# A change to a kernel

A Trainium2 kernel in Tile for eight cores. Each change is traced through the code before it is run; then its result is given, and at the end why.

## The inputs

From the reference program:

~~~python
D_MODEL = 1024
BATCH = 1
SEQ = 256
DEPTH = 1
HEAD_DIM = 64
BRANCH_HEADS = 6
BRANCH_WIDTH = BRANCH_HEADS * HEAD_DIM
N_BRANCH = 5
MOBA_BLOCK = 256
MOBA_TOPK = 3
MOBA_QCHUNK = 64
DILATED_GROUPS = ((128, 1), (512, 4), (2048, 16))
N_DIL_GROUPS = 3
BAND = 128
FOX_BLOCK = 128
GDN_CHUNK = 64
CONV_K = 4
MEM_LEN = 256
MEM_HEADS = 4
MEM_HEAD_DIM = BRANCH_WIDTH // MEM_HEADS
A_QKV = 3 * BRANCH_WIDTH
B_QK = 2 * N_DIL_GROUPS * BRANCH_WIDTH
B_V = BRANCH_WIDTH
C_QKV = 3 * BRANCH_WIDTH
C_F = BRANCH_HEADS
D_QKV = 3 * BRANCH_WIDTH
D_BETA = BRANCH_HEADS
D_DECAY = BRANCH_HEADS
E_Q = BRANCH_WIDTH
Z_W = N_BRANCH * BRANCH_WIDTH
MERGE_W = N_BRANCH * D_MODEL
IN_SPLIT_SIZES = (A_QKV, B_QK, B_V, C_QKV, C_F, D_QKV, D_BETA, D_DECAY, E_Q, Z_W, MERGE_W)
D_IN = A_QKV + B_QK + B_V + C_QKV + C_F + D_QKV + D_BETA + D_DECAY + E_Q + Z_W + MERGE_W
DEEPNORM_ALPHA = (2 * DEPTH) ** 0.25
DEEPNORM_BETA = (8 * DEPTH) ** -0.25
NEG = -1e30
LN_EPS = 1e-5
RMS_EPS = 1e-6
def setup_float32(seed: int = 0) -> dict:
    key = jax.random.key(0)
    ks = jax.random.split(key, 16)
    nrm = jax.random.normal
    x = nrm(ks[0], (BATCH, SEQ, D_MODEL), jnp.float32)
    mem = nrm(ks[1], (BATCH, MEM_LEN, D_MODEL), jnp.float32)
    mem_ln_g = 1.0 + 0.02 * nrm(ks[2], (D_MODEL,), jnp.float32)
    mem_ln_b = 0.02 * nrm(ks[3], (D_MODEL,), jnp.float32)
    w_in = nrm(ks[4], (DEPTH, D_MODEL, D_IN), jnp.float32) * D_MODEL ** -0.5
    b_in = 0.02 * nrm(ks[5], (DEPTH, D_IN), jnp.float32)
    conv_w = nrm(ks[6], (DEPTH, CONV_K, D_QKV), jnp.float32) * CONV_K ** -0.5
    a_log = jnp.log(jax.random.uniform(ks[7], (DEPTH, BRANCH_HEADS), jnp.float32, 1.0, 16.0))
    dt = jnp.exp(jax.random.uniform(ks[8], (DEPTH, BRANCH_HEADS), jnp.float32, np.log(1e-3), np.log(1e-1)))
    dt_bias = dt + jnp.log(-jnp.expm1(-dt))
    gdn_norm_w = 1.0 + 0.02 * nrm(ks[9], (DEPTH, HEAD_DIM), jnp.float32)
    w_mem_kv = nrm(ks[10], (DEPTH, D_MODEL, 2 * BRANCH_WIDTH), jnp.float32) * D_MODEL ** -0.5
    w_branch = nrm(ks[11], (DEPTH, N_BRANCH, BRANCH_WIDTH, D_MODEL), jnp.float32) * (BRANCH_WIDTH ** -0.5 * DEEPNORM_BETA)
    w_out = nrm(ks[12], (DEPTH, D_MODEL, D_MODEL), jnp.float32) * (D_MODEL ** -0.5 * DEEPNORM_BETA)
    ln_g = 1.0 + 0.02 * nrm(ks[13], (DEPTH, D_MODEL), jnp.float32)
    ln_b = 0.02 * nrm(ks[14], (DEPTH, D_MODEL), jnp.float32)
    return {'x': x, 'mem': mem, 'mem_ln_g': mem_ln_g, 'mem_ln_b': mem_ln_b, 'w_in': w_in, 'b_in': b_in, 'conv_w': conv_w, 'a_log': a_log, 'dt_bias': dt_bias, 'gdn_norm_w': gdn_norm_w, 'w_mem_kv': w_mem_kv, 'w_branch': w_branch, 'w_out': w_out, 'ln_g': ln_g, 'ln_b': ln_b}
def setup_float32(seed=0):
    import zlib
    import numpy as np
    out = dict(_drawn_inputs(seed))
    spreads = {}
    factors = {'mem': 5.7,
     'mem_ln_g': 8.0,
     'mem_ln_b': 24.464,
     'b_in': 8.0,
     'a_log': 2.93,
     'gdn_norm_w': 64.0,
     'w_mem_kv': 5.579,
     'ln_g': 7.523,
     'ln_b': 7.871}
    for name, (base, spread) in spreads.items():
        noise = np.random.default_rng([zlib.crc32(name.encode()), seed]).standard_normal(out[name].shape)
        drawn = base * np.exp(spread * noise) if base else spread * noise
        out[name] = jnp.asarray(drawn.astype(out[name].dtype))
    for name, factor in factors.items():
        out[name] = (out[name] * factor).astype(out[name].dtype)
    return out
def setup_inputs():
    return {k: jnp.asarray(v).astype(jnp.bfloat16) for k, v in setup_float32(0).items()}
~~~

## The kernel

This version passes the check below. Parts that the changes do not touch are left out, as marked.

~~~python
import contextlib
import numpy as np
import ml_dtypes
import concourse.bass as bass
from concourse import mybir
BF = mybir.dt.bfloat16
F16 = mybir.dt.float16
F32 = mybir.dt.float32
AF = mybir.ActivationFunctionType
ALU = mybir.AluOpType
AX = mybir.AxisListType
ET = mybir.EngineType
NEGM = -1e30
ALPHA = 2.0 ** 0.25
GROUPS = [list(range(8))]
ALL = ("core_a", "core_b", "hbm")
OFF_D = 4998
OFF_SM2 = 6150
OFF_EQ = 6162
OFF_Z = 6546
OFF_M = 8466
def input_shard_spec():
    return {"mem": (None, ALL, None), "w_branch": (None, None, None, ALL), "w_out": (None, ALL, None)}
# ... lines 24 to 40 left out
def kernel(tc, ins, outs, dbg=None):
    nc = tc.nc
    out = outs[0]
    V, A, P, T, SP = nc.vector, nc.scalar, nc.gpsimd, nc.tensor, nc.sync
# ... lines 45 to 51 left out
    with contextlib.ExitStack() as es:
# ... lines 53 to 57 left out
        def sb(shape, dt, name):
            return pool.tile(shape, dt, name=name)
        def psP(shape, dt=F32):
            return pP.tile(shape, dt, name="psP", tag="P")
        def psS(shape, dt=F32):
            return pS.tile(shape, dt, name="psS", tag="S")
        def psD(shape, dt=F32):
            return pD.tile(shape, dt, name="psD", tag="D")
        queued = []
        gate = []
        def last_of(engine):
            return next(i.name for i in reversed(list(nc.cur_bb.bb.instructions)) if i.engine == engine)
        def load(out, in_, window=5):
            ins_ = SP.dma_start(out=out, in_=in_).ins
            if gate:
                tc.add_manual_dep(ins_, gate.pop(), mybir.DependencyInfo(mybir.DependencyClass.Sync, mybir.DependencyReason.DATA), reason="load gate")
            if len(queued) >= window:
                tc.add_manual_dep(ins_, queued[-window], mybir.DependencyInfo(mybir.DependencyClass.Sync, mybir.DependencyReason.DATA), reason="load window")
            queued.append(ins_.name)
# ... lines 77 to 80 left out
        A.dma_start(out=x_t[1][:], in_=xv[:, 1])
        memr = sb([128, 256], BF, "memr")
        A.dma_start(out=memr[:], in_=ins["mem"][0].rearrange("s (q f) -> (s q) f", q=4))
        grp = sb([128, 128], F32, "grp")
        brow = sb([1, 36], BF, "brow")
        P.dma_start(out=brow[:, 0:24].rearrange("a (u c) -> a u c", u=2), in_=b_row[:, 4992:4992 + 2 * 1158].rearrange("a (u c) -> a u c", u=2)[:, :, 0:12])
        P.dma_start(out=brow[:, 24:30], in_=ins["a_log"][:, :])
        P.dma_start(out=brow[:, 30:36], in_=ins["dt_bias"][:, :])
        P.dma_start(out=grp[:], in_=tg_d[:, :])
# ... lines 90 to 96 left out
        P.affine_select(out=ident[:], in_=ident[:], pattern=[[-1, 128]], compare_op=ALU.is_equal, fill=0.0, base=0, channel_multiplier=1)
# ... lines 98 to 106 left out
        U = sb([128, 4, 128], F32, "U")
# ... lines 108 to 111 left out
        P.dma_start(out=cwr[0:4].rearrange("j (f c) -> j f c", f=3),
                    in_=ins["conv_w"][0].rearrange("j (f c) -> j f c", f=3)[:, :, ds(hd * 64, 64)])
        P.dma_start(out=cwr[4:5].rearrange("j (f c) -> j f c", f=3),
                    in_=b_row[:, OFF_D:OFF_D + 1152].rearrange("j (f c) -> j f c", f=3)[:, :, ds(hd * 64, 64)])
        P.dma_start(out=rowm[0:8], in_=ins["mem_ln_g"][:].rearrange("(k p) -> k p", p=128))
        P.dma_start(out=rowm[8:16], in_=ins["mem_ln_b"][:].rearrange("(k p) -> k p", p=128))
        P.affine_select(out=U[:, 0:2], in_=U[:, 0:2], pattern=[[0, 2], [1, 128]], compare_op=ALU.is_ge, fill=0.0, base=0, channel_multiplier=-1)
# ... lines 119 to 129 left out
        load(out=wf[1][:], in_=w_in[:, :, ds(o_up, 384)])
        bzr = sb([2, 128], BF, "bzr")
        def pool_rows():
            P.dma_start(out=rows[0:5], in_=b_row[0, OFF_M:OFF_M + 5120].rearrange("(n c) -> n c", n=5)[:, ds(pid * 128, 128)])
            P.dma_start(out=rows[5:7, 0:96], in_=b_row[0, OFF_EQ:OFF_EQ + 3840].rearrange("(n c) -> n c", n=2)[:, ds(he * 96, 96)])
            P.dma_start(out=bzr[0:1, 0:64], in_=b_row[:, OFF_D:OFF_D + 384][:, ds(hd * 64, 64)])
            P.dma_start(out=bzr[0:1, 64:128], in_=b_row[:, OFF_Z + 1152:OFF_Z + 1536][:, ds(hd * 64, 64)])
            P.dma_start(out=bzr[1:2, 0:64], in_=ins["gdn_norm_w"][:, :])
            P.dma_start(out=bzr[1:2, 64:128], in_=ins["gdn_norm_w"][:, :])
        wqz = sb([128, 8, 128], BF, "wqz")
        load(out=wqz[:, :, 0:64], in_=w_in[:, :, OFF_D:OFF_D + 384][:, :, ds(hd * 64, 64)])
        load(out=wqz[:, :, 64:128], in_=w_in[:, :, OFF_Z + 1152:OFF_Z + 1536][:, :, ds(hd * 64, 64)])
        tb_s = sb([128, 768], BF, "tb_s")
        load(out=tb_s[:], in_=tb_d[:, :])
        catd, catp = tb_s[:, 0:384], tb_s[:, 384:768]
        wkvm = ins["w_mem_kv"][0].rearrange("(k p) c -> p k c", p=128)
        wE = [sb([128, 8, 96], BF, f"wE{i}") for i in range(4)]
        load(out=wE[2][:], in_=wkvm[:, :, 0:384][:, :, ds(he * 96, 96)])
        wM = [sb([128, 8, 128], BF, f"wM{n}") for n in range(5)]
        def load_m(n):
            load(out=wM[n][:], in_=w_in[:, :, OFF_M + 1024 * n:OFF_M + 1024 * n + 1024][:, :, ds(pid * 128, 128)])
        wbrE = sb([96, 4, 128], BF, "wbrE")
        wbr = sb([96, 4, 4, 128], BF, "wbr")
        wout = sb([128, 1024], BF, "wout")
        xr = sb([128, 256], BF, "xr")
        lng = sb([128, 2, 256], BF, "lng")
        ones = sb([128, 256], BF, "ones")
        V.memset(ones[:], 1.0)
        hk = sb([128, 259], BF, "hk")
        V.memset(hk[:, 0:3], 0.0)
        hq = sb([64, 259], BF, "hq")
        V.memset(hq[:, 0:3], 0.0)
        Fs = sb([128, 8, 256], BF, "Fs")
        V.memset(Fs[:, 6:8], 0.0)
        mhalf = sb([128, 2], F32, "mhalf")
        V.memset(mhalf[:], -0.5)
        phalf = sb([128, 2], F32, "phalf")
        V.memset(phalf[:], 0.5)
        Fr = sb([128, 8, 256], BF, "Fr")
        memg = sb([128, 8, 8, 32], F16, "memg")
        mems = sb([128, 8, 32], F16, "mems")
        oS = sb([128, 3, 256], BF, "oS")
        ogA = sb([128, 4, 2, 256], BF, "ogA")
        ogB = sb([128, 4, 256], BF, "ogB")
        oEs = sb([96, 128], BF, "oEs")
        oER = sb([96, 8, 128], BF, "oER")
        oDs = sb([64, 256], BF, "oDs")
        ogD = sb([128, 4, 256], BF, "ogD")
        Oe = [sb([128, 1024], BF, f"Oe{t}") for t in range(2)]
        Zr = sb([128, 8, 256], BF, "Zr")
        fin = sb([128, 256], BF, "fin")
        finR = sb([128, 8, 256], BF, "finR")
        cc = es.enter_context(tc.collective(
            replica_groups=GROUPS,
            shared_outs=[Fr[:], memg[:], ogA[:], ogB[:], oER[:], ogD[:], Zr[0:64], Zr[64:128], finR[:]],
            sems=9))
        sF, sMm, sO, sO2, sE, sD, sZ0, sZ1, sFin = cc.sems
        mst = sb([128, 2], F32, "mst")
        mag = sb([128, 4], F32, "mag")
        mn = sb([128, 256], F16, "mn")
        colm = sb([128, 16], F32, "colm")
        def dummies(n):
            pwarm = psD([128, 256])
            for _ in range(n):
                T.matmul(pwarm[:], lhsT=warm[:, 0:128], rhs=warm[:], start=True, stop=True)
        mjunk = sb([128, 256], BF, "mjunk")
        V.tensor_reduce(out=mst[:, 0:1], in_=memr[:], axis=AX.X, op=ALU.add)
        V.scalar_tensor_tensor(out=mjunk[:], in0=memr[:], scalar=1.0, in1=memr[:], op0=ALU.mult, op1=ALU.mult, accum_out=mst[:, 1:2])
        dummies(14)
        xT = sb([128, 8, 256], BF, "xT")
        for t in range(2):
            px = [psP([128, 4, 128], BF), psS([128, 4, 128], BF)]
            for k in range(8):
                T.transpose(px[k // 4][:, k % 4, :], x_t[t][:, 128 * k:128 * k + 128], ident[:])
            V.tensor_copy(out=xT[:, 0:4, 128 * t:128 * t + 128], in_=px[0][:])
            A.copy(out=xT[:, 4:8, 128 * t:128 * t + 128], in_=px[1][:])
        dummies(6)
        pool_rows()
        Um = sb([128, 2, 128], F32, "Um")
        P.tensor_copy(out=Um[:, 0], in_=U[:, 0])
        P.tensor_scalar(out=Um[:, 1], in0=U[:, 0], scalar1=-1.0, scalar2=None, op0=ALU.add)
        identh = sb([128, 128], F16, "identh")
        V.tensor_copy(out=identh[:], in_=ident[:])
        def mem_stats():
            pms = psD([128, 2])
            T.matmul(pms[:], lhsT=grp[:], rhs=mst[:], start=True, stop=True)
            V.tensor_copy(out=mag[:, 0:2], in_=pms[:])
            V.tensor_tensor(out=mag[:, 2:3], in0=mag[:, 0:1], in1=mag[:, 0:1], op=ALU.mult)
            V.scalar_tensor_tensor(out=mag[:, 3:4], in0=mag[:, 1:2], scalar=1e-5, in1=mag[:, 2:3], op0=ALU.add, op1=ALU.subtract)
            P.tensor_tensor(out=mag[:, 3:4], in0=mag[:, 3:4], in1=mhalf[:, 0:1], op=ALU.pow)
        def mem_norm():
            V.tensor_scalar(out=mn[:], in0=memr[:], scalar1=mag[:, 0:1], scalar2=mag[:, 3:4], op0=ALU.subtract, op1=ALU.mult)
            pcm = psD([128, 16])
            T.matmul(pcm[:], lhsT=rowm[:], rhs=ident[0:16, 0:16], start=True, stop=True)
            V.tensor_copy(out=colm[:], in_=pcm[:])
            pmt = psD([128, 2, 128], F16)
            for t in range(2):
                T.transpose(pmt[:, t, :], mn[:, 128 * t:128 * t + 128], identh[:])
            mt = sb([128, 8, 32], F32, "mt")
            def kqs(ap):
                return ap.rearrange("p (q t) -> p t q", t=2).unsqueeze(3).to_broadcast([128, 2, 4, 32])
            V.tensor_tensor(out=mt[:].rearrange("p (q t) s -> p t q s", t=2), in0=pmt[:].rearrange("p t (s q) -> p t q s", q=4), in1=kqs(colm[:, 0:8]), op=ALU.mult)
            P.tensor_tensor(out=mems[:], in0=mt[:], in1=colm[:, 8:16].unsqueeze(2).to_broadcast([128, 8, 32]), op=ALU.add)
            cc.remote_dma_broadcast_einops(memg[:], mems[:], remote_sem=sMm, repeat="R p k s -> S p R k s")
            cc.wait_inc(sMm, 16, acquire=[memg[:]])
        cwT = sb([128, 2, 5], F32, "cwT")
        col = sb([128, 7], F32, "col")
        colf = sb([128, 6], F32, "colf")
        colz = sb([128, 2], F32, "colz")
        G = sb([128, 2, 2], F32, "G")
        Et = sb([128, 384], F32, "Et")
        def pair():
            return psD([128, 2, 128]), psD([128, 2, 128])
        def split_copy(dst, src):
            A.copy(out=dst[:, 0:2], in_=src[0][:])
            V.tensor_copy(out=dst[:, 2:4], in_=src[1][:])
        def gdn():
# ... lines 247 to 258 left out
            V.scalar_tensor_tensor(out=W2[:], in0=S4[:, :, 0:4:2], scalar=-1.0, in1=S4[:, :, 0:4:2], op0=ALU.mult, op1=ALU.max)
            A.activation(out=W2[:], in_=W2[:], func=AF.Exp, scale=-1.0)
            A.activation(out=W2[:], in_=W2[:], func=AF.Ln, bias=1.0)
            R2 = sb([128, 2, 2], F32, "R2")
            V.tensor_scalar(out=R2[:, :, 0], in0=S4[:, :, 0], scalar1=-1.0, scalar2=0.0, op0=ALU.mult, op1=ALU.max)
            V.tensor_scalar(out=R2[:, :, 1], in0=S4[:, :, 2], scalar1=0.0, scalar2=None, op0=ALU.max)
            ea = sb([128, 2, 2], F32, "ea")
            A.activation(out=ea[:, :, 0], in_=S4[:, :, 3], func=AF.Exp)
            A.activation(out=ea[:, :, 1], in_=S4[:, :, 1], func=AF.Exp, scale=-1.0)
            A.preload_act_table_set("exp_and_others")
            pcw = psD([128, 2, 5])
# ... lines 270 to 296 left out
            thD = sb([128, 256], F32, "thD")
            A.activation(out=thD[:], in_=pcv[:], func=AF.Tanh, scale=0.5)
            ngc = sb([128, 3], F32, "ngc")
            V.tensor_scalar(out=ngc[:, 0:2], in0=pg[:, 0:2], scalar1=-1.0, scalar2=None, op0=ALU.mult)
            V.tensor_tensor(out=ngc[:, 2:3], in0=pg[:, 2:3], in1=ngc[:, 0:1], op=ALU.add)
            A.activation(out=Et[:, 0:128], in_=pE[:, 0:128], func=AF.Exp, bias=ngc[:, 0:1])
            A.activation(out=Et[:, 128:256], in_=pE[:, 128:256], func=AF.Exp, bias=ngc[:, 2:3])
            A.activation(out=Et[:, 256:384], in_=pE[:, 256:384], func=AF.Exp, bias=ngc[:, 1:2])
            beta = sb([128, 2], F32, "beta")
            V.tensor_scalar(out=beta[:], in0=ea[:, :, 1], scalar1=1.0, scalar2=None, op0=ALU.add)
# ... lines 307 to 332 left out
            NT = sb([128, 384], BF, "NT")
# ... lines 334 to 336 left out
            def bc2(m):
                return m.unsqueeze(1).to_broadcast([128, 2, 128])
            NN = sb([128, 4, 128], BF, "NN")
# ... lines 340 to 343 left out
            for t in range(2):
                T.transpose(pn[:, t, :], NN[:, 2 + t, :], ident[:])
            A.copy(out=NN[:, 0:2, :], in_=pn[:])
            P1 = sb([128, 4, 128], BF, "P1")
            for l in range(3):
                P.tensor_tensor(out=Bt[:, l], in0=NTd, in1=bc2(lvm[l]), op=ALU.mult)
            yield
            def square(N_, name):
                p = pair()
                for h in range(2):
                    for t in range(2):
                        T.matmul(p[h][:, t, :], lhsT=N_[:, 2 - 2 * h + t, :], rhs=N_[:, 2 * h + t, :], start=True, stop=True)
                d = sb([128, 4, 128], BF, name)
                yield
                split_copy(d, p)
                return d
            def prod(Pm, N_, name):
                p = pair()
                T.matmul(p[0][:], lhsT=ident[:], rhs=Pm[:, 0:2], start=True, stop=False)
                for t in range(2):
                    T.matmul(p[0][:, t, :], lhsT=Pm[:, 2 + t, :], rhs=N_[:, t, :], start=False, stop=(t == 1))
                for t in range(2):
                    T.matmul(p[1][:, t, :], lhsT=N_[:, t, :], rhs=Pm[:, 2 + t, :], start=True, stop=True)
                d = sb([128, 4, 128], BF, name)
                yield
                A.copy(out=d[:, 0:2], in_=p[0][:])
                V.tensor_tensor(out=d[:, 2:4], in0=p[1][:], in1=Pm[:, 2:4], op=ALU.add)
                return d
# ... lines 372 to 386 left out
            except StopIteration as e_:
                P4 = e_.value
            N8 = sb([128, 2, 128], BF, "N8")
            A.copy(out=N8[:], in_=p8[:])
            yield
            X = yield from prod(P4, N8, "X16")
            yield
            for l in range(3):
                py = [psD([128, 128]), psD([128, 128])]
                Y = sb([128, 2, 128], BF, f"Y{l}")
                for t in range(2):
                    T.matmul(py[t][:], lhsT=Bt[:, l, t, :], rhs=X[:, t, :], start=True, stop=True)
                yield
                A.copy(out=Y[:, 0], in_=py[0][:])
                V.tensor_copy(out=Y[:, 1], in_=py[1][:])
                yield
                Xn = sb([128, 4, 128], BF, f"X{l}")
                if l < 2:
# ... lines 405 to 410 left out
                    yield
                    A.copy(out=Xn[:, 0:2], in_=pz[0][:])
                    V.tensor_tensor(out=Xn[:, 2:4], in0=pz[1][:], in1=X[:, 2:4], op=ALU.add)
                else:
# ... lines 415 to 418 left out
                    yield
                    A.copy(out=Xn[:, 2], in_=pz[0][:])
                    V.tensor_tensor(out=Xn[:, 3], in0=pz[1][:], in1=X[:, 3], op=ALU.add)
                X = Xn
# ... lines 423 to 447 left out
            for t in range(2):
                A.activation(out=junk[:, t], in_=po[:, t], func=AF.Square, accum_out=so[:, t:t + 1])
            V.tensor_copy(out=Osb[:], in_=po[:])
            V.scalar_tensor_tensor(out=so[:], in0=so[:], scalar=1.0 / 64, in1=eq[:], op0=ALU.mult, op1=ALU.add)
# ... lines 452 to 458 left out
            V.tensor_tensor(out=oDs[:], in0=poT[:], in1=st_["zb"][:], op=ALU.mult)
            cc.remote_dma_broadcast_einops(ogD[:], oDs[:], remote_sem=sD, repeat="R (p j) s -> S (R p) j s", sizes=dict(p=16))
            cc.wait_inc(sD, 16, acquire=[ogD[:]])
            yield
        acc = sb([128, 256], BF, "acc")
        tg = sb([128, 5, 256], F32, "tg")
        st_ = {}
        def fill():
            def proj(ps, w, rhs, yld=True):
                for k in range(8):
                    T.matmul(ps, lhsT=w[:, k, :], rhs=rhs(k), start=(k == 0), stop=(k == 7))
                    if k == 3 and yld:
                        yield
                yield
# ... lines 473 to 482 left out
            zd = sb([128, 256], F32, "zd")
            A.activation(out=zd[64:128], in_=pq[64:128], func=AF.Identity, bias=colz[64:128, 0:1])
            yield
            kT, vT, cj, sv = st_["kT"], st_["vT"], st_["cj"], st_["sv"]
# ... lines 487 to 491 left out
            for t in range(2):
                A.activation(out=bv[:, t, :], in_=pv[:, t, :], func=AF.Copy, scale=sv[:, t:t + 1])
            st_["bv"] = bv
            pcq = psP([64, 256])
# ... lines 496 to 498 left out
            tq = sb([64, 256], F32, "tq")
            A.activation(out=tq[:], in_=pcq[:], func=AF.Tanh, scale=0.5)
            zt = sb([128, 256], F32, "zt")
            A.activation(out=zt[64:128], in_=zd[64:128], func=AF.Tanh, scale=0.5)
            P.tensor_scalar(out=zt[64:128], in0=zt[64:128], scalar1=1.0, scalar2=None, op0=ALU.add)
            P.tensor_tensor(out=zt[64:128], in0=zt[64:128], in1=zd[64:128], op=ALU.mult)
# ... lines 505 to 507 left out
            pkE = psP([96, 256])
            yield from proj(pkE[:].rearrange("p (r s) -> p r s", r=8), wE[2], lambda k: memg[:, :, k, :])
            sqq = sb([64, 256], BF, "sqq")
            V.tensor_tensor(out=sqq[:], in0=qT[:], in1=qT[:], op=ALU.mult)
            yield
            kE = sb([96, 256], F16, "kE")
            A.copy(out=kE[:], in_=pkE[:])
            pqE = psP([96, 128])
            yield from proj(pqE[:], wE[0], lambda k: xT[:, k, ds(qt * 128, 128)], False)
# ... lines 517 to 524 left out
            AT = sb([128, 384], BF, "AT")
# ... lines 526 to 539 left out
            PE_ = sb([128, 256], BF, "PE_")
            A.activation(out=PE_[:], in_=pSE[:], func=AF.Exp, bias=smE[:, 0:1], accum_out=smE[:, 1:2])
            pvT = psP([96, 256])
            yield from proj(pvT[:].rearrange("p (r s) -> p r s", r=8), wE[3], lambda k: memg[:, :, k, :])
            vTE = sb([96, 256], BF, "vTE")
            A.copy(out=vTE[:], in_=pvT[:])
            V.reciprocal(out=smE[:, 1:2], in_=smE[:, 1:2])
            dgE = sb([128, 128], BF, "dgE")
# ... lines 548 to 558 left out
            tE = sb([96, 128], F32, "tE")
            A.activation(out=tE[:], in_=zE[:], func=AF.Tanh, scale=0.5)
            ptE = psP([128, 2, 128])
            for m in range(2):
                T.matmul(ptE[:, m, :], lhsT=PE_[:, 128 * m:128 * m + 128], rhs=dgE[:], start=True, stop=True)
            yield
            PTE = sb([128, 2, 128], BF, "PTE")
            A.copy(out=PTE[:], in_=ptE[:])
            V.scalar_tensor_tensor(out=zE[:], in0=tE[:], scalar=1.0, in1=zE[:], op0=ALU.add, op1=ALU.mult)
            yield
# ... lines 569 to 572 left out
            V.tensor_tensor(out=oEs[:], in0=poE[:], in1=zE[:], op=ALU.mult)
            cc.remote_dma_broadcast_einops(oER[:], oEs[:], remote_sem=sE, repeat="R p f -> S p R f")
            cc.wait_inc(sE, 16, acquire=[oER[:]])
        def merges():
            for n in (4, 0, 2, 1, 3):
                yield from merge(n)
        def attend():
            Vn = sb([128, 3, 2, 64], BF, "Vn")
            tz = sb([128, 3, 256], F32, "tz")
            gz = sb([128, 3, 256], BF, "gz")
            bq = [Fr[0:64, 1 + g, :] for g in range(3)]
            bk = [Fr[0:64, 4 + g, :] for g in range(3)]
            nmB = sb([128, 3], F32, "nmB")
            smB = sb([128, 3], F32, "smB")
            PB = sb([128, 3, 3, 128], BF, "PB")
            def scores(ps, q, k, forget):
                T.matmul(ps[:, 0:128], lhsT=q[:, 0:128], rhs=k[:, 0:128], start=True, stop=False)
                T.matmul(ps[:, 128:384], lhsT=q[:, 128:256], rhs=k[:, 0:256], start=False, stop=False)
                if forget:
                    T.matmul(ps[:, 0:256], lhsT=G[:, 0, 0:1].to_broadcast([128, 128]), rhs=Um[:].rearrange("p a c -> p (a c)"), start=False, stop=False)
                    T.matmul(ps[:, 256:384], lhsT=G[:, 1, 0:1].to_broadcast([128, 128]), rhs=U[:, 0], start=False, stop=False)
                T.matmul(ps[:, 0:128], lhsT=ident[:], rhs=catd[:, 0:128], start=False, stop=False)
                T.matmul(ps[:, 256:384], lhsT=ident[:], rhs=catd[:, 0:128], start=False, stop=True)
            def norm_diag(n, sums, engine=None):
                rs = sb([128, 2], F32, f"rs{n}")
                V.reciprocal(out=rs[:], in_=sums)
                dg = sb([128, 2, 128], BF, f"dg{n}")
                for t in range(2):
                    if engine is None:
                        V.tensor_scalar(out=dg[:, t], in0=ident[:], scalar1=rs[:, t:t + 1], scalar2=0.5, op0=ALU.mult, op1=ALU.mult)
                    else:
                        engine.tensor_scalar(out=dg[:, t], in0=ident[:], scalar1=rs[:, t:t + 1], scalar2=0.5, op0=ALU.mult, op1=ALU.mult)
                return dg
            def transp(blocks, dg):
                pt = psS([128, 384])
                for b, (t, parts) in enumerate(blocks):
                    for i, ap in enumerate(parts):
                        T.matmul(pt[:, 128 * b:128 * b + 128], lhsT=ap, rhs=dg[:, t], start=(i == 0), stop=(i == len(parts) - 1))
                return pt
            def tcopy(n, pt, copy):
                PT = sb([128, 384], BF, f"PT{n}")
                copy(out=PT[:], in_=pt[:])
                return PT
            def value(n, PT):
                po_ = psS([128, 256])
                T.matmul(po_[64:128, :], lhsT=Vn[:, n, 0, :], rhs=PT[:, 0:256], start=True, stop=False)
                T.matmul(po_[64:128, 128:256], lhsT=Vn[:, n, 1, :], rhs=PT[:, 256:384], start=False, stop=True)
                return po_
            def gated(n, po_):
                V.tensor_tensor(out=oS[64:128, (0, 2, 1)[n], :], in0=po_[64:128, :], in1=gz[64:128, n, :], op=ALU.mult)
            def tri(Pm):
                return [(0, [Pm[:, 0:128]]), (1, [Pm[:, 128:256]]), (1, [Pm[:, 256:384]])]
            def bscore(b, ps):
                qi, ki = ((0, 0), (1, 0), (1, 1))[b]
                for g in range(3):
                    T.matmul(ps[:, g, :], lhsT=bq[g][:, 128 * qi:128 * qi + 128], rhs=bk[g][:, 128 * ki:128 * ki + 128], start=(g == 0), stop=False)
                T.matmul(ps[:], lhsT=ident[:], rhs=(catp if b == 1 else catd).rearrange("p (g c) -> p g c", g=3), start=False, stop=True)
            def bmax(b, ps):
                V.tensor_reduce(out=nmB[:, b:b + 1], in_=ps[:], axis=AX.XY, op=ALU.max, negate=True)
            def bexp(b, ps):
                c = min(b, 1)
                A.activation(out=PB[:, b], in_=ps[:], func=AF.Exp, scale=0.125, bias=nmB[:, c:c + 1], accum_out=smB[:, b:b + 1])
            def maxes(n, ps):
                nm = sb([128, 2], F32, f"nm{n}")
                V.tensor_reduce(out=nm[:, 0:1], in_=ps[:, 0:128], axis=AX.X, op=ALU.max, negate=True)
                V.tensor_reduce(out=nm[:, 1:2], in_=ps[:, 128:384], axis=AX.X, op=ALU.max, negate=True)
                V.tensor_scalar(out=nm[:], in0=nm[:], scalar1=0.125, scalar2=None, op0=ALU.mult)
                return nm
            def exps(n, ps, nm):
                Pm = sb([128, 384], BF, f"Pm{n}")
                sm = sb([128, 2], F32, f"sm{n}")
                A.activation(out=Pm[:, 0:128], in_=ps[:, 0:128], func=AF.Exp, scale=0.125, bias=nm[:, 0:1], accum_out=sm[:, 0:1])
                A.activation(out=Pm[:, 128:384], in_=ps[:, 128:384], func=AF.Exp, scale=0.125, bias=nm[:, 1:2], accum_out=sm[:, 1:2])
                return Pm, sm
            def gate_z(n):
                P.tensor_scalar(out=tz[64:128, n], in0=tz[64:128, n], scalar1=1.0, scalar2=None, op0=ALU.add)
                P.tensor_tensor(out=gz[64:128, n], in0=tz[64:128, n], in1=Fr[64:128, 5 + n, :], op=ALU.mult)
            psA = psS([128, 384])
            scores(psA, Fr[64:128, 0, :], Fr[64:128, 1, :], False)
            yield
            nmA = maxes(0, psA)
            A.activation(out=tz[64:128], in_=Fr[64:128, 5:8, :], func=AF.Tanh, scale=0.5)
            for n in (0, 2, 1):
                gate_z(n)
            psC = psS([128, 384])
            scores(psC, Fr[64:128, 2, :], Fr[64:128, 3, :], True)
            yield
            PmA, smA = exps(0, psA, nmA)
            nmC = maxes(2, psC)
            psB = [psS([128, 3, 128])]
            bscore(0, psB[0])
            yield
            PmC, smC = exps(2, psC, nmC)
            bmax(0, psB[0])
            V.tensor_scalar(out=nmB[:, 0:1], in0=nmB[:, 0:1], scalar1=0.125, scalar2=None, op0=ALU.mult)
            dgA = norm_diag(0, smA[:])
            psB.append(psS([128, 3, 128]))
            bscore(1, psB[1])
            yield
            bexp(0, psB[0])
            bmax(1, psB[1])
            dgC = norm_diag(2, smC[:], P)
            psB.append(psS([128, 3, 128]))
            bscore(2, psB[2])
            yield
            bmax(2, psB[2])
            V.tensor_tensor(out=nmB[:, 1:2], in0=nmB[:, 1:2], in1=nmB[:, 2:3], op=ALU.min)
            V.tensor_scalar(out=nmB[:, 1:2], in0=nmB[:, 1:2], scalar1=0.125, scalar2=None, op0=ALU.mult)
            yield
            bexp(1, psB[1])
            bexp(2, psB[2])
            pvt = psS([128, 2, 2, 64], BF)
            for n, slot in ((0, 0), (1, 7)):
                for t in range(2):
                    T.transpose(pvt[:, n, t, :], Fr[0:64, slot, 128 * t:128 * t + 128], ident[0:64, 0:64])
            yield
            V.tensor_copy(out=Vn[:, 0:2], in_=pvt[:])
            pvt2 = psS([128, 2, 64], BF)
            for t in range(2):
                T.transpose(pvt2[:, t, :], Fr[64:128, 4, 128 * t:128 * t + 128], ident[64:128, 64:128])
            yield
            V.tensor_copy(out=Vn[:, 2], in_=pvt2[:])
            V.tensor_tensor(out=smB[:, 1:2], in0=smB[:, 1:2], in1=smB[:, 2:3], op=ALU.add)
            ptA = transp(tri(PmA), dgA)
            yield
            PTA = tcopy(0, ptA, A.copy)
            ptC = transp(tri(PmC), dgC)
            yield
            PTC = tcopy(2, ptC, V.tensor_copy)
            voA = value(0, PTA)
            yield
            gated(0, voA)
            voC = value(2, PTC)
            yield
            gated(2, voC)
            cc.remote_dma_broadcast_einops(ogA[:], oS[64:128, 0:2], remote_sem=sO, repeat="R (p j) n s -> S (R p) j n s", sizes=dict(p=16))
            cc.wait_inc(sO, 16, acquire=[ogA[:]])
            dgB = norm_diag(1, smB[:, 0:2])
            yield
            ptB = transp([(0, [PB[:, 0, g] for g in range(3)]), (1, [PB[:, 1, g] for g in range(3)]), (1, [PB[:, 2, g] for g in range(3)])], dgB)
            yield
            PTB = tcopy(1, ptB, A.copy)
            yield
            voB = value(1, PTB)
            yield
            gated(1, voB)
            cc.remote_dma_broadcast_einops(ogB[:], oS[64:128, 2], remote_sem=sO2, repeat="R (p j) s -> S (R p) j s", sizes=dict(p=16))
            cc.wait_inc(sO2, 16, acquire=[ogB[:]])
        bMf = sb([128, 5], F32, "bMf")
        def merge(n):
            if n == 4:
                V.tensor_scalar(out=bMf[:], in0=col[:, 0:5], scalar1=0.5, scalar2=None, op0=ALU.mult)
            pg = psD([128, 256])
            for k in range(8):
                T.matmul(pg[:], lhsT=wM[n][:, k, :], rhs=xT[:, k, :], start=(k == 0), stop=(k == 7))
                if k == 3:
                    yield
            yield
            A.activation(out=tg[:, n], in_=pg[:], func=AF.Tanh, scale=0.5, bias=bMf[:, n:n + 1])
        def fields(u, g):
            pf = (psP if (3 * u + g) % 2 == 0 else psS)([128, 256])
            for k in range(8):
                T.matmul(pf[:], lhsT=wf[u][:, k, 128 * g:128 * g + 128], rhs=xT[:, k, :], start=(k == 0), stop=(k == 7))
                if k == 3:
                    yield
            yield
            for h in range(2):
                dst, src, b = Fs[64 * u:64 * u + 64, 2 * g + h], pf[64 * h:64 * h + 64], colf[64 * h:64 * h + 64, 3 * u + g:3 * u + g + 1]
                if g % 2 == 0:
                    A.activation(out=dst, in_=src, func=AF.Identity, bias=b)
                else:
                    V.tensor_scalar(out=dst, in0=src, scalar1=b, scalar2=None, op0=ALU.add)
            yield
        def first():
            f00 = fields(0, 0)
            next(f00)
            pcf = psD([128, 6])
            T.matmul(pcf[:], lhsT=rowf[:], rhs=ident[0:6, 0:6], start=True, stop=True)
            V.tensor_copy(out=colf[:], in_=pcf[:])
            yield
            yield from f00
            yield from fields(0, 1)
            mem_stats()
            yield from fields(0, 2)
            yield from fields(1, 0)
            mem_norm()
            yield from fields(1, 1)
            yield from fields(1, 2)
            gate.append(last_of(ET.Activation))
            cc.remote_dma_broadcast_einops(Fr[:], Fs[:], remote_sem=sF, rearrange="R p S f -> S p R f")
            cc.wait_inc(sF, 16, acquire=[Fr[:]])
            load(out=wE[0][:], in_=w_in[:, :, OFF_EQ:OFF_EQ + 384][:, :, ds(he * 96, 96)])
            load(out=wE[3][:], in_=wkvm[:, :, 384:768][:, :, ds(he * 96, 96)])
            load(out=wE[1][:], in_=w_in[:, :, OFF_Z + 1536:OFF_Z + 1920][:, :, ds(he * 96, 96)])
            load_m(4)
            load(out=wbrE[:], in_=ins["w_branch"][0, 4].rearrange("(h d) c -> d h c", d=96))
            load_m(0)
            load_m(2)
            load(out=wbr[:].rearrange("p n j c -> p n (j c)"), in_=ins["w_branch"][0, 0:4].rearrange("n (p j) c -> p n (j c)", j=4))
            load_m(1)
            load(out=wout[:], in_=ins["w_out"][0])
            load_m(3)
            for t in range(2):
                load(out=xr[64 * t:64 * t + 64], in_=ins["x"][0, 128 * t:128 * t + 128].rearrange("s (q f) -> (s q) f", q=4)[ds(pid * 64, 64), :])
            for i, nm_ in enumerate(("ln_g", "ln_b")):
                load(out=lng[:, i], in_=ins[nm_][0].rearrange("(q f) -> q f", q=4).unsqueeze(0).to_broadcast([32, 4, 256]))
            yield from fill()
        streams = dict(G=gdn(), F=first(), A=attend(), M=merges())
        order = "GGGFFGFFGFFGFFGFFGFFGFFGFF" + "GFGF" * 4 + "GAGF" * 3 + "GAGFM" + "GAFM" * 30
        for n in order:
            if n == "d":
                if streams:
                    dummies(2)
            elif n in streams and next(streams[n], "end") == "end":
                del streams[n]
        assert not streams
        gn = sb([128, 5, 256], F32, "gn")
        ogs = {0: lambda j: ogA[0:96, j, 0, :], 2: lambda j: ogA[0:96, j, 1, :], 1: lambda j: ogB[0:96, j, :], 3: lambda j: ogD[0:96, j, :]}
        gB = sb([128, 256], BF, "gB")
        def branch(n):
            py = psD([128, 256])
            dst = gB[:] if n == 1 else gn[:, n]
            if n == 4:
                for h in range(4):
                    T.matmul(py[:], lhsT=wbrE[:, h, :], rhs=oER[:, 2 * h:2 * h + 2, :].rearrange("p a b -> p (a b)"), start=(h == 0), stop=(h == 3))
            else:
                for j in range(4):
                    T.matmul(py[:], lhsT=wbr[:, n, j, :], rhs=ogs[n](j), start=(j == 0), stop=(j == 3))
            V.scalar_tensor_tensor(out=dst, in0=tg[:, n], scalar=1.0, in1=py[:], op0=ALU.add, op1=ALU.mult)
        acc2 = sb([128, 256], F32, "acc2")
        branch(3)
        branch(0)
        V.tensor_tensor(out=acc2[:], in0=gn[:, 3], in1=gn[:, 0], op=ALU.add)
        branch(2)
        V.tensor_tensor(out=acc2[:], in0=acc2[:], in1=gn[:, 2], op=ALU.add)
        branch(4)
        branch(1)
        V.tensor_tensor(out=acc[:], in0=acc2[:], in1=gn[:, 4], op=ALU.add)
        pw = [[psP([128, 512]), psP([128, 512])], [psS([128, 512]), psS([128, 512])]]
        def out_proj(y, first):
            for t in range(2):
                for h in range(2):
                    T.matmul(pw[t][h][:], lhsT=y[:, 128 * t:128 * t + 128], rhs=wout[:, 512 * h:512 * h + 512], start=first, stop=not first)
        out_proj(acc, True)
        out_proj(gB, False)
        for t, sZ in enumerate((sZ0, sZ1)):
            A.copy(out=Oe[t][:, 0:512], in_=pw[t][0][:])
            V.tensor_copy(out=Oe[t][:, 512:1024], in_=pw[t][1][:])
            cc.remote_dma_broadcast_einops(Zr[64 * t:64 * t + 64], Oe[t][:], remote_sem=sZ, rearrange="R (S p) (q f) -> S (p q) R f", sizes=dict(q=4))
            cc.wait_inc(sZ, 16, acquire=[Zr[64 * t:64 * t + 64]])
        dummies(12)
        xa = sb([128, 256], F32, "xa")
        V.tensor_scalar(out=xa[:], in0=xr[:], scalar1=ALPHA, scalar2=None, op0=ALU.mult)
        pz = psD([128, 256])
        for r in range(8):
            T.matmul(pz[:], lhsT=ident[:], rhs=Zr[:, r, :], start=(r == 0), stop=(r == 7))
        zf = sb([128, 256], F32, "zf")
        st = sb([128, 2], F32, "st")
        V.scalar_tensor_tensor(out=zf[:], in0=pz[:], scalar=0.5, in1=xa[:], op0=ALU.mult, op1=ALU.add, accum_out=st[:, 0:1])
        zsq = sb([128, 256], F32, "zsq")
        V.scalar_tensor_tensor(out=zsq[:], in0=zf[:], scalar=1.0, in1=zf[:], op0=ALU.mult, op1=ALU.mult, accum_out=st[:, 1:2])
        pst = psD([128, 2])
        T.matmul(pst[:], lhsT=grp[:], rhs=st[:], start=True, stop=True)
        mv = sb([128, 4], F32, "mv")
        V.tensor_copy(out=mv[:, 0:2], in_=pst[:])
        V.tensor_tensor(out=mv[:, 2:3], in0=mv[:, 0:1], in1=mv[:, 0:1], op=ALU.mult)
        V.scalar_tensor_tensor(out=mv[:, 3:4], in0=mv[:, 1:2], scalar=1e-5, in1=mv[:, 2:3], op0=ALU.add, op1=ALU.subtract)
        P.tensor_tensor(out=mv[:, 3:4], in0=mv[:, 3:4], in1=mhalf[:, 0:1], op=ALU.pow)
        V.scalar_tensor_tensor(out=zf[:], in0=zf[:], scalar=mv[:, 0:1], in1=lng[:, 0], op0=ALU.subtract, op1=ALU.mult)
        V.scalar_tensor_tensor(out=fin[:], in0=zf[:], scalar=mv[:, 3:4], in1=lng[:, 1], op0=ALU.mult, op1=ALU.add)
        cc.remote_dma_broadcast_einops(finR[:], fin[:], remote_sem=sFin, repeat="R p f -> S p R f")
        cc.wait_inc(sFin, 16, acquire=[finR[:]])
        for t in range(2):
            (SP if t == 0 else A).dma_start(
                out=out[0, 128 * t:128 * t + 128, :].rearrange("(r p) (q f) -> r (p q) f", r=8, q=4).rearrange("r m f -> m r f"),
                in_=finR[64 * t:64 * t + 64])
        if dbg is not None:
            dbg(nc, locals())
~~~

## The check

Each version is built for the chip and then run in the instruction-level simulator with its race detector on. The run must end, and the outputs must be finite and agree with the reference within bounds. A version can fail by a data race, a semaphore race, a deadlock, NaN or inf, wrong values, a read of memory that it has not written, or a refusal by the build. The simulator fills memory that was never written with NaN and refuses most reads of bytes that still belong to an earlier tile. Tile gives a tile its slot at its first write; tiles of one tag take their slots in the order in which the code first writes them, while other ready work may be reordered; a deadlock over slots is found when the kernel is built. The race detector takes semaphore waits and drains, with what follows from them, as order. Queue order serves between TensorE's matmuls and transposes, except in the row-tile case below; on another engine it does not order a compute instruction's write after an earlier compute instruction's read, whatever the distance. It also counts as data races, when nothing orders them, two engines on one PSUM bank and 32-partition quadrant, reads included; two matmuls from different row tiles of one tiling mode into one bank and quadrant; and two Pool instructions in which different Q7 cores both read or both write the same 16 partitions, the cores being counted from each operand's start partition. A wait on an engine's compute instruction covers its earlier compute instructions. Most reads of SBUF or PSUM bytes last written under another tensor's name are refused, padding included.

## Change 1, to the kernel above

~~~diff
--- before.py
+++ after.py
@@ -181,9 +181,9 @@
         finR = sb([128, 8, 256], BF, "finR")
         cc = es.enter_context(tc.collective(
             replica_groups=GROUPS,
-            shared_outs=[Fr[:], memg[:], ogA[:], ogB[:], oER[:], ogD[:], Zr[0:64], Zr[64:128], finR[:]],
-            sems=9))
-        sF, sMm, sO, sO2, sE, sD, sZ0, sZ1, sFin = cc.sems
+            shared_outs=[Fr[0:64], Fr[64:128], memg[:], ogA[:], ogB[:], oER[:], ogD[:], Zr[0:64], Zr[64:128], finR[:]],
+            sems=10))
+        sF0, sF1, sMm, sO, sO2, sE, sD, sZ0, sZ1, sFin = cc.sems
         mst = sb([128, 2], F32, "mst")
         mag = sb([128, 4], F32, "mag")
         mn = sb([128, 256], F16, "mn")
@@ -647,55 +647,64 @@
             def gate_z(n):
                 P.tensor_scalar(out=tz[64:128, n], in0=tz[64:128, n], scalar1=1.0, scalar2=None, op0=ALU.add)
                 P.tensor_tensor(out=gz[64:128, n], in0=tz[64:128, n], in1=Fr[64:128, 5 + n, :], op=ALU.mult)
-            psA = psS([128, 384])
-            scores(psA, Fr[64:128, 0, :], Fr[64:128, 1, :], False)
-            yield
-            nmA = maxes(0, psA)
-            A.activation(out=tz[64:128], in_=Fr[64:128, 5:8, :], func=AF.Tanh, scale=0.5)
-            for n in (0, 2, 1):
-                gate_z(n)
-            psC = psS([128, 384])
-            scores(psC, Fr[64:128, 2, :], Fr[64:128, 3, :], True)
-            yield
-            PmA, smA = exps(0, psA, nmA)
-            nmC = maxes(2, psC)
             psB = [psS([128, 3, 128])]
             bscore(0, psB[0])
             yield
-            PmC, smC = exps(2, psC, nmC)
             bmax(0, psB[0])
             V.tensor_scalar(out=nmB[:, 0:1], in0=nmB[:, 0:1], scalar1=0.125, scalar2=None, op0=ALU.mult)
-            dgA = norm_diag(0, smA[:])
             psB.append(psS([128, 3, 128]))
             bscore(1, psB[1])
             yield
             bexp(0, psB[0])
             bmax(1, psB[1])
-            dgC = norm_diag(2, smC[:], P)
             psB.append(psS([128, 3, 128]))
             bscore(2, psB[2])
             yield
             bmax(2, psB[2])
             V.tensor_tensor(out=nmB[:, 1:2], in0=nmB[:, 1:2], in1=nmB[:, 2:3], op=ALU.min)
             V.tensor_scalar(out=nmB[:, 1:2], in0=nmB[:, 1:2], scalar1=0.125, scalar2=None, op0=ALU.mult)
-            yield
-            bexp(1, psB[1])
-            bexp(2, psB[2])
             pvt = psS([128, 2, 2, 64], BF)
             for n, slot in ((0, 0), (1, 7)):
                 for t in range(2):
                     T.transpose(pvt[:, n, t, :], Fr[0:64, slot, 128 * t:128 * t + 128], ident[0:64, 0:64])
             yield
+            bexp(1, psB[1])
+            bexp(2, psB[2])
             V.tensor_copy(out=Vn[:, 0:2], in_=pvt[:])
+            yield
+            psA = psS([128, 384])
+            scores(psA, Fr[64:128, 0, :], Fr[64:128, 1, :], False)
+            V.tensor_tensor(out=smB[:, 1:2], in0=smB[:, 1:2], in1=smB[:, 2:3], op=ALU.add)
+            dgB = norm_diag(1, smB[:, 0:2])
+            yield
+            nmA = maxes(0, psA)
+            A.activation(out=tz[64:128], in_=Fr[64:128, 5:8, :], func=AF.Tanh, scale=0.5)
+            for n in (1, 0, 2):
+                gate_z(n)
+            ptB = transp([(0, [PB[:, 0, g] for g in range(3)]), (1, [PB[:, 1, g] for g in range(3)]), (1, [PB[:, 2, g] for g in range(3)])], dgB)
+            yield
+            PTB = tcopy(1, ptB, V.tensor_copy)
+            PmA, smA = exps(0, psA, nmA)
+            psC = psS([128, 384])
+            scores(psC, Fr[64:128, 2, :], Fr[64:128, 3, :], True)
+            yield
+            nmC = maxes(2, psC)
+            voB = value(1, PTB)
+            yield
+            PmC, smC = exps(2, psC, nmC)
+            dgA = norm_diag(0, smA[:])
             pvt2 = psS([128, 2, 64], BF)
             for t in range(2):
                 T.transpose(pvt2[:, t, :], Fr[64:128, 4, 128 * t:128 * t + 128], ident[64:128, 64:128])
             yield
             V.tensor_copy(out=Vn[:, 2], in_=pvt2[:])
-            V.tensor_tensor(out=smB[:, 1:2], in0=smB[:, 1:2], in1=smB[:, 2:3], op=ALU.add)
             ptA = transp(tri(PmA), dgA)
+            dgC = norm_diag(2, smC[:])
             yield
             PTA = tcopy(0, ptA, A.copy)
+            gated(1, voB)
+            cc.remote_dma_broadcast_einops(ogB[:], oS[64:128, 2], remote_sem=sO2, repeat="R (p j) s -> S (R p) j s", sizes=dict(p=16))
+            cc.wait_inc(sO2, 16, acquire=[ogB[:]])
             ptC = transp(tri(PmC), dgC)
             yield
             PTC = tcopy(2, ptC, V.tensor_copy)
@@ -707,17 +716,6 @@
             gated(2, voC)
             cc.remote_dma_broadcast_einops(ogA[:], oS[64:128, 0:2], remote_sem=sO, repeat="R (p j) n s -> S (R p) j n s", sizes=dict(p=16))
             cc.wait_inc(sO, 16, acquire=[ogA[:]])
-            dgB = norm_diag(1, smB[:, 0:2])
-            yield
-            ptB = transp([(0, [PB[:, 0, g] for g in range(3)]), (1, [PB[:, 1, g] for g in range(3)]), (1, [PB[:, 2, g] for g in range(3)])], dgB)
-            yield
-            PTB = tcopy(1, ptB, A.copy)
-            yield
-            voB = value(1, PTB)
-            yield
-            gated(1, voB)
-            cc.remote_dma_broadcast_einops(ogB[:], oS[64:128, 2], remote_sem=sO2, repeat="R (p j) s -> S (R p) j s", sizes=dict(p=16))
-            cc.wait_inc(sO2, 16, acquire=[ogB[:]])
         bMf = sb([128, 5], F32, "bMf")
         def merge(n):
             if n == 4:
@@ -743,6 +741,10 @@
                 else:
                     V.tensor_scalar(out=dst, in0=src, scalar1=b, scalar2=None, op0=ALU.add)
             yield
+        def send_fields(u):
+            lo, hi = 64 * u, 64 * u + 64
+            cc.remote_dma_broadcast_einops(Fr[lo:hi], Fs[lo:hi], remote_sem=(sF0, sF1)[u], rearrange="R p S f -> S p R f")
+            cc.wait_inc((sF0, sF1)[u], 16, acquire=[Fr[lo:hi]])
         def first():
             f00 = fields(0, 0)
             next(f00)
@@ -754,13 +756,13 @@
             yield from fields(0, 1)
             mem_stats()
             yield from fields(0, 2)
+            send_fields(0)
             yield from fields(1, 0)
             mem_norm()
             yield from fields(1, 1)
             yield from fields(1, 2)
             gate.append(last_of(ET.Activation))
-            cc.remote_dma_broadcast_einops(Fr[:], Fs[:], remote_sem=sF, rearrange="R p S f -> S p R f")
-            cc.wait_inc(sF, 16, acquire=[Fr[:]])
+            send_fields(1)
             load(out=wE[0][:], in_=w_in[:, :, OFF_EQ:OFF_EQ + 384][:, :, ds(he * 96, 96)])
             load(out=wE[3][:], in_=wkvm[:, :, 384:768][:, :, ds(he * 96, 96)])
             load(out=wE[1][:], in_=w_in[:, :, OFF_Z + 1536:OFF_Z + 1920][:, :, ds(he * 96, 96)])
@@ -778,7 +780,7 @@
                 load(out=lng[:, i], in_=ins[nm_][0].rearrange("(q f) -> q f", q=4).unsqueeze(0).to_broadcast([32, 4, 256]))
             yield from fill()
         streams = dict(G=gdn(), F=first(), A=attend(), M=merges())
-        order = "GGGFFGFFGFFGFFGFFGFFGFFGFF" + "GFGF" * 4 + "GAGF" * 3 + "GAGFM" + "GAFM" * 30
+        order = "GGGFFFGFFGFFGFFGFFGAFFG" + "AFG" * 4 + "AGFG" * 3 + "GAFM" * 30
         for n in order:
             if n == "d":
                 if streams:
@@ -800,21 +802,22 @@
                     T.matmul(py[:], lhsT=wbr[:, n, j, :], rhs=ogs[n](j), start=(j == 0), stop=(j == 3))
             V.scalar_tensor_tensor(out=dst, in0=tg[:, n], scalar=1.0, in1=py[:], op0=ALU.add, op1=ALU.mult)
         acc2 = sb([128, 256], F32, "acc2")
-        branch(3)
-        branch(0)
-        V.tensor_tensor(out=acc2[:], in0=gn[:, 3], in1=gn[:, 0], op=ALU.add)
-        branch(2)
-        V.tensor_tensor(out=acc2[:], in0=acc2[:], in1=gn[:, 2], op=ALU.add)
-        branch(4)
-        branch(1)
-        V.tensor_tensor(out=acc[:], in0=acc2[:], in1=gn[:, 4], op=ALU.add)
         pw = [[psP([128, 512]), psP([128, 512])], [psS([128, 512]), psS([128, 512])]]
         def out_proj(y, first):
             for t in range(2):
                 for h in range(2):
                     T.matmul(pw[t][h][:], lhsT=y[:, 128 * t:128 * t + 128], rhs=wout[:, 512 * h:512 * h + 512], start=first, stop=not first)
+        branch(3)
+        branch(1)
+        V.tensor_tensor(out=acc2[:], in0=gn[:, 3], in1=gB[:], op=ALU.add)
+        branch(4)
+        V.tensor_tensor(out=acc[:], in0=acc2[:], in1=gn[:, 4], op=ALU.add)
         out_proj(acc, True)
-        out_proj(gB, False)
+        branch(0)
+        branch(2)
+        acc3 = sb([128, 256], BF, "acc3")
+        V.tensor_tensor(out=acc3[:], in0=gn[:, 0], in1=gn[:, 2], op=ALU.add)
+        out_proj(acc3, False)
         for t, sZ in enumerate((sZ0, sZ1)):
             A.copy(out=Oe[t][:, 0:512], in_=pw[t][0][:])
             V.tensor_copy(out=Oe[t][:, 512:1024], in_=pw[t][1][:])
~~~

### Trace

1. Hunks in diff order.
 - Collective: `Fr[:]` becomes `Fr[0:64], Fr[64:128]`, and `sems` goes from 9 to 10 with `sF0, sF1`.
 - `attend`: the B scores (Fr partitions 0-63) move ahead of A and C (Fr partitions 64-127). Tag S order becomes psB0, psB1, psB2, pvt, psA, ptB, psC, voB, pvt2, ptA, ptC, voA, voC. `PTB` moves to V, `dgC` from P to V, and the `ogB` send goes before the `ogA` send.
 - New `send_fields(u)`: half u of Fs into half u of Fr, on `sF0` or `sF1`.
 - `first`: `send_fields(0)` after `fields(0, 2)`, `send_fields(1)` after `fields(1, 2)`.
 - `order` is a new string.
 - Tail: branches run 3, 1, 4, then `out_proj(acc, True)`, then 0, 2, new `acc3`, and `out_proj(acc3, False)`.

2. Collective list. Ten shared outs stand beside ten names: sF0, sF1, sMm, sO, sO2, sE, sD, sZ0, sZ1, sFin. Each half has its own semaphore, waited once at 16, so no increment for one half can fill the other's wait. The counts agree.

3. Does `send_fields(0)` send finished bytes? `fields(0, g)` writes `Fs[0:64, 2 * g + h]` for g = 0, 1, 2, so slots 0-5, and `V.memset(Fs[:, 6:8], 0.0)` gives slots 6-7. All eight are written in the code before the call, which follows `yield from fields(0, 2)`. Closed for the source side.

4. Segments of stream F, needed to place the sends. `fields` has three yields: at k == 3, after the loop, after the copies.
 - F1: `next(f00)` consumes the k == 3 yield, then `pcf`, and first's own yield.
 - F2, F3: rest of fields(0,0).
 - F4-F6: fields(0,1). F7-F9: `mem_stats` and fields(0,2).
 - F10: `send_fields(0)`, start of fields(1,0); F11, F12 its rest.
 - F13-F15: `mem_norm` and fields(1,1). F16-F18: fields(1,2).
 - F19: `gate.append`, `send_fields(1)`, the loads, start of `fill`.

5. Segments of stream A after the change.
 - A1: bscore(0). A2: bmax(0), bscore(1). A3: bexp(0), bmax(1), bscore(2).
 - A4: bmax(2), the `min`, and the pvt transposes, up to the yield after them.
 - A5: bexp(1), bexp(2), `V.tensor_copy(out=Vn[:, 0:2], in_=pvt[:])`, then the added `yield`.
 - A6: `psA = psS([128, 384])` and `scores(psA, Fr[64:128, 0, :], Fr[64:128, 1, :], False)`.
 - A7: maxes(0), the Tanh on `Fr[64:128, 5:8, :]`, `gate_z`, ptB.

6. Run the order string. `"GGGFFFGFFGFFGFFGFFGAFFG"` is GGG, FFF (F3), GFF (F5), GFF (F7), GFF (F9), GFF (F11), G, A1, FF (F13), G. So A1 comes after F11, and `send_fields(0)` stood in F10: the acquire of `Fr[0:64]` is written before bscore(0) reads `bq` and `bk`, all on partitions 0-63. A1 to A4 read only that half. That part of the split is consistent.

7. Next is `"AFG" * 4`: A2, F14; A3, F15; A4, F16; A5, F17. Then `"AGFG" * 3`: first trip A6, G, F18, G; second A7, G, F19, G; third A8, G, F20, G. Is `Fr[64:128]` acquired before A6? No. At A6 stream F has done 17 segments. Even the copies that fill `Fs[64:128, 4:6]` belong to F18, and `send_fields(1)`, with `cc.wait_inc((sF0, sF1)[u], 16, acquire=[Fr[lo:hi]])`, belongs to F19.

8. Could the miscount be on the F side? Checks: `mem_stats` and `mem_norm` contain no yield, being plain functions. `next(f00)` skips one yield but first's own `yield` after `pcf` replaces it, so six fields calls still give 18. The earlier string gave 16 + 8 = 24 F segments before its first A, beyond 19, so that code had no such exposure. The count stands: A6 is two F segments early, and A7, before F19, is early as well.

9. What would the machine do at A6? Tile derives dependencies from code order. The matmuls of `scores` read `Fr[64:128, 0]` and `Fr[64:128, 1]`, and no earlier instruction writes partitions 64-127 of Fr: the acquire of half 0 covers `Fr[0:64]` only, and no memset of Fr is printed. So the read takes no wait on `sF1`. It is ordered, if at all, as an access before the later acquire. Those bytes hold whatever was there at the start: never written, NaN filled. The Tanh of A7 and `gate_z` read slots 5-7 of that half the same way.

10. Could the incoming remote write instead be met as a race? A peer's send depends on its own F18 copies, and whether a ready signal holds it behind this core's earlier reads is not shown; the Trainium skill does not say. In either case the bytes are likely not yet delivered at the read, since every peer runs the same program and even this core's own contribution is sent later in its code.

11. Slots of tag S, briefly. The bank split among P, S and D is left out; `pw` needs at least two S. With two, pvt in A4 needs psB1's slot, released by bexp(1) in A5, and the F16 tile of fields(1,2) needs psB2's, released by bexp(2). Does either bexp depend on pvt or that tile? They read psB, nmB and write PB, smB, all produced before. So no cycle follows here.

12. Other new pieces. `PTB` through `V.tensor_copy` reads PSUM and writes SBUF, legal for that engine. `dgC` on V takes fp32 pointer scalars from SBUF. `smB[:, 1:2]` is summed in A6 after bexp(1) and bexp(2) in A5. `voB` (A9) reads `Vn[:, 1]`, written in A5. `gated(1, voB)` stands after `gate_z(1)`, and precedes the `ogB` send.

13. Tail. The sum is gn3 + gB + gn4 through `acc` and gn0 + gn2 through `acc3`: all five branches once. `gn[:, 1]` stays unread. The four `pw` tiles are distinct and opened by `start=True`, then closed by the second call; branch tiles between them use tag D. `wout` multiplies both addends, so the result differs only by rounding.

14. Weighing. Semaphores, slots and the tail close on the printed lines. The A6 read is certain by code order on every schedule: scores on `Fr[64:128]` are issued with no wait on `sF1`, before the acquire is even written. The expected first failure is a read of bytes that were never written; the NaN it yields, or a race with the later remote write, ranks behind it.

Verdict before the run: it reads memory that it has not written, or goes out of bounds (chance of passing: 4 in 100).

### Result

The version read memory that it had not written, or went out of bounds.

~~~text
concourse.bass_interp.WorkerFailure: Worker process crashed during simulation: 1 (exit code 1), 2 (exit code 1), 3 (exit code 1), 4 (exit code 1), 5 (exit code 1), 6 (exit code 1), 7 (exit code 1), 8 (exit code 1)
Worker 1 raised RuntimeError: Attempt to read data for sbuf tensor Fr_223 (id: 46) accessed memory that's uninitialized
(The other workers' errors are in this exception's `raised`, and on stderr.)
~~~

## Trying a fix

Steps 7 to 9 found this: the uninitialized `Fr_223` is `Fr`, whose partitions 64-127 segment A6 reads before F19 writes the acquire. The repair must put F18 and F19 ahead of A6. The order string is the line at fault, so two `FG` pairs go in there.

~~~diff
--- before.py
+++ after.py
@@ -781,5 +781,5 @@
             yield from fill()
         streams = dict(G=gdn(), F=first(), A=attend(), M=merges())
-        order = "GGGFFFGFFGFFGFFGFFGAFFG" + "AFG" * 4 + "AGFG" * 3 + "GAFM" * 30
+        order = "GGGFFFGFFGFFGFFGFFGAFFG" + "AFG" * 4 + "FG" * 2 + "AGFG" * 3 + "GAFM" * 30
         for n in order:
             if n == "d":
~~~

After A5 and F17 the string now runs F18, G, F19, G and only then A6, so every read of `Fr[64:128]` follows its acquire and waits for `sF1`. Each stream still gets at least its former number of turns. The risk is the shifted order of slots in tag D, since M now starts after G22; the earlier strings put it after G20 and G26. A fault hidden behind the first read stays possible, but the printed lines show none. Chance of passing: 85 in 100.

The patched version passed the check.

The pass confirms the new order: A6 now comes after F19, so the upper-half reads wait for their count. This cures the fault on the printed code (not run on a chip), makes the upper-half reads wait only for the receive that they need, and changes only the order string of the change. F18, F19 and two G turns are now written before A6; F18 and F19 no longer follow A6 and A7. No run tested the tail or the moved operands alone.

## Why change 1 failed

The rule comes from the tools: `cc.wait_inc` by default executes nothing, and of this core's accesses to the `acquire=` bytes only those that are written later in the code wait for the count. A read written earlier gets no wait. The old kernel was protected by one acquire of all of `Fr` and 24 F segments before its first A.

A chip could be harmed too (not run): the engines are unsynchronised, and without a wait TensorE can take stale bytes into the A scores.

The trace in hindsight. The forecast was right. Step 7 decided it, with the F segments of step 4 and the string of step 6, and these hold on a recount, as do the 24 F segments of step 8. Step 10 inferred from code order that the bytes had not arrived, a guess that the message bears out. Step 11 rested on left-out pool lines, as it said. The patched version keeps the segments of `attend` and the tail and differs only in the order string, so the tail sum, the split semaphores and V's new operands, which the trace cleared, pass together in it.

To carry over. When a receive is split into parts and generators are re-interleaved, count the segments in the order string and check that each part's `cc.wait_inc` is written before the first read of that part.
